# A change to a kernel

A Trainium2 kernel in Tile. Each change is traced through the code before it is run; then its result is given, and at the end why.

## The inputs

From the reference program:

~~~python
D_MODEL = 1024
BATCH = 1
SEQ = 256
DEPTH = 2
N_MIXERS = 2
HEAD_DIM = 128
GDN_HEADS = D_MODEL // HEAD_DIM
GDN_CONV = 4
GDN_CHUNK = 64
NSA_Q_HEADS = D_MODEL // HEAD_DIM
NSA_KV_HEADS = NSA_Q_HEADS // 4
CMP_LEN = 32
CMP_STRIDE = 16
SLC_BLOCK = 64
SLC_TOPK = 16
WINDOW = 512
NSA_Q_BLOCK = 64
MEM_TOKENS = 256
MEM_HEADS = 4
NUM_BUCKETS = 32
MAX_DISTANCE = 128
D_FF = ((8 * D_MODEL // 3 + 255) // 256) * 256
FFN_CONV = 3
MEM_WIDTH = MEM_HEADS * HEAD_DIM
MIX_WIDTH = D_MODEL + MEM_WIDTH
GDN_COLS = 4 * GDN_HEADS * HEAD_DIM + 2 * GDN_HEADS
NSA_KV_WIDTH = NSA_KV_HEADS * HEAD_DIM
NSA_COLS = NSA_Q_HEADS * HEAD_DIM + 6 * NSA_KV_WIDTH + 3 * NSA_Q_HEADS
N_GDN = (DEPTH + 1) // 2
N_NSA = DEPTH // 2
EPS = 1e-6
GRID_W = 64
CTX_LEN = 256
HEAD_DIM_2 = 64
ATTN_WIDTH = D_MODEL // 2
N_Q_HEADS = ATTN_WIDTH // HEAD_DIM_2
N_KV_HEADS = 2
Q_GROUP = N_Q_HEADS // N_KV_HEADS
KV_WIDTH = N_KV_HEADS * HEAD_DIM_2
ATTN_SCALE = HEAD_DIM_2 ** -0.5
Q_BLOCK = 128
N_MOD = 9
def setup_inputs(seed=0):
    out = dict(first_inputs(seed))
    for name, value in second_inputs(seed + 1).items():
        if name != "x":
            out[name + "_2"] = value
    return out
def setup_inputs(seed=0):
    import zlib
    import numpy as np
    out = dict(_drawn_inputs(seed))
    spreads = {}
    factors = {'norm_mix_w': 3.047,
     'norm_ffn_w': 2.767,
     'mem_norm_w': 8.0,
     'gdn_norm_w': 4.857,
     'nsa_cmp_pos_k': 8.0,
     'nsa_cmp_pos_v': 10.825,
     'ffn_conv_b': 4.04,
     'ctx_2': 5.216,
     'b_mod_2': 3.765,
     'qk_norm_g_2': 8.0,
     'pool_scale_2': 5.241,
     'v_norm_g_2': 5.536,
     'b_sp_2': 5.444,
     'rel_bias': 2.908}
    for name, (base, spread) in spreads.items():
        noise = np.random.default_rng([zlib.crc32(name.encode()), seed]).standard_normal(out[name].shape)
        drawn = base * np.exp(spread * noise) if base else spread * noise
        out[name] = __import__('jax').numpy.asarray(drawn.astype(out[name].dtype))
    for name, factor in factors.items():
        out[name] = (out[name] * factor).astype(out[name].dtype)
    return out
~~~

## The kernel

This version passes the check below. Parts that the changes do not touch are left out, as marked.

~~~python
# ... lines 1 to 6 stand in the diff
from concourse import mybir
from concourse._compat import with_exitstack
F32 = mybir.dt.float32
F32R = mybir.dt.float32r
BF16 = mybir.dt.bfloat16
AF = mybir.ActivationFunctionType
OP = mybir.AluOpType
AX = mybir.AxisListType
P = 128
D = 1024
S = 256
KD = D // P
DFF = 2816
NFC = DFF // 256
EPS = 1e-6
NEG = -1.0e30
C_ID, C_TRIU, C_FLIP, C_MASK, C_ROPE, C_POOL = 0, 128, 256, 384, 544, 800
C_END = C_POOL + 2048
def shape_constants():
# ... lines 26 to 44 left out
    for g, w in enumerate((2, 4, 8, 16)):
# ... lines 46 to 63 left out
def interleave(gens, width):
    gens, live = list(gens), []
    while gens or live:
        while gens and len(live) < width:
            live.append(gens.pop(0))
        for g in list(live):
            if next(g, live) is live:
                live.remove(g)
def play(gens):
    for g in gens:
        next(g, None)
def pipeline(items, first, second, ahead):
    done = []
    for i in range(len(items) + ahead):
        if i < len(items):
            done.append(first(*items[i]))
        if i >= ahead:
            second(*items[i - ahead], done[i - ahead])
class Cols:
# ... lines 83 to 85 left out
    def finish(self):
        while self.rest:
            self.rest.pop(0)()
# ... lines 89 to 92 left out
class Ahead:
    def __init__(self, load):
        self.load, self.w = load, None
    def start(self):
        if self.w is None:
            self.w = self.load()
        return self.w
class Net:
    def __init__(self, ctx, tc, a, out):
        self.ctx, self.tc, self.nc, self.a, self.out = ctx, tc, tc.nc, a, out
        pool = lambda name, **k: ctx.enter_context(tc.tile_pool(name=name, **k))
        self.cst = pool("cst", bufs=1)
        self.wp = pool("wp", bufs=3)
        self.pg = pool("pg", bufs=20)
        self.scp = pool("scp", bufs=8)
        self.sm = pool("sm", bufs=4)
        self.mp = pool("mp", bufs=2)
# ... lines 110 to 116 stand in the diff
        self.n += 1
        t = self.pg.tile([P, 1024], dt, tag="pg", name=f"{name}{self.n}")
        n = int(np.prod(shape))
        return t[:, :n] if len(shape) == 1 else view(t[:, :n], shape)
    def sc(self, dt=F32):
        self.n += 1
        return self.scp.tile([P, 512], dt, tag="sc", name=f"sc{self.n}")
    def small(self, tag, n, bufs=None):
        self.n += 1
        return self.sm.tile([P, n], F32, tag=tag, name=f"{tag}{self.n}", bufs=bufs)
    def bank(self, tag="ps"):
        self.n += 1
        return self.ps.tile([P, 512], F32, tag=tag, bufs=7 if tag == "ps" else 1, name=f"{tag}{self.n}")
    def cols(self, name):
        mk = lambda s: [self.page(name + s, (4, S), F32R) for _ in range(2)]
        return Cols(mk("h"), mk("l"))
    def first_constants(self):
# ... lines 134 to 139 left out
        self.pick = self.cst.tile([P, 34], F32, name="pick")
        nc.vector.memset(self.pick, 0.0)
        nc.vector.memset(self.pick[:, 1::2], 1.0)
# ... lines 143 to 161 left out
        ps = self.bank()
        self.tr(ps[:, :r], t[:r], self.ident[:r, :r])
        nc.vector.tensor_copy(self.vec[:, c0:c0 + r], ps[:, :r])
    def constants(self):
# ... lines 166 to 171 left out
        for i, group in enumerate([
# ... lines 173 to 185 left out
    def w(self, src, shape, pages=False):
# ... lines 187 to 192 left out
        for i, x in enumerate(srcs):
            self.nc.sync.dma_start(rv[i * q:(i + 1) * q], x)
        if pages:
            hi, lo = ([self.page("w", (1024,), F32R) for _ in range(2)] for _ in range(2))
# ... lines 197 to 202 left out
            with self.held():
                self.nc.scalar.activation(hi[i], rh, AF.Copy)
            for j in range(2):
                c = slice(j * m // 2, (j + 1) * m // 2)
                self.nc.vector.tensor_tensor(lo[i][:, c], rh[:, c], hi[i][:, c].bitcast(F32), op=OP.subtract)
        hi, lo = ([y for x in xs for y in ([x[:, k * n:(k + 1) * n] for k in range(kk // 2)])] for xs in (hi, lo))
        return list(zip(hi, lo))
    def wk(self, w, k, sl=slice(None)):
        return w[k][0][:, sl], w[k][1][:, sl]
    def split(self, hi, lo, src):
        self.nc.scalar.activation(hi, src, AF.Copy)
        self.nc.vector.tensor_tensor(lo, src, hi.bitcast(F32), op=OP.subtract)
    def held(self):
        return nullcontext() if self.hold is None else self.tc.issue_after(self.hold)
    def mm(self, *a, **k):
# ... lines 218 to 232 stand in the diff
        mm(out, l[0], r[1], start=False, stop=False)
        mm(out, l[1], r[0], start=False, stop=stop)
    def rstd(self, ss, n, scale, tag):
        r = self.small(tag, n)
        self.nc.vector.tensor_scalar(r, ss, scale, EPS, op0=OP.mult, op1=OP.add)
        self.nc.gpsimd.tensor_tensor(r, r, self.mhalf[:, :n], op=OP.pow)
        return r
    def sumsq(self, x):
        ss = self.small("ss", 2)
        for c in range(2):
            self.nc.scalar.activation(self.sc(BF16), x[:, c * 512:(c + 1) * 512], AF.Square, scale=1.0 / 32,
                                      accum_out=ss[:, c:c + 1])
        return ss
    def sumsq4(self, x, out):
        junk = self.sc()
# ... lines 248 to 255 left out
    def norm_t(self, x, t, outs, ss=None, later=False):
        nc = self.nc
        r = self.row_rstd(self.sumsq(x) if ss is None else ss)
        tok = slice(t * P, (t + 1) * P)
        xn = [self.sc() for _ in range(2)]
        nc.vector.tensor_scalar(xn[0], x[:, :512], r, None, op0=OP.mult)
        nc.scalar.activation(xn[1], x[:, 512:], AF.Copy, scale=r)
        if later:
            queue = self.soon if later == "soon" else outs[0][2].rest
            queue.append(lambda: self.norm_cols(xn, tok, outs))
        else:
            self.norm_cols(xn, tok, outs)
    def norm_cols(self, xn, tok, outs):
        nc = self.nc
        for b in range(2):
            ps = view(self.transpose4([xn[b][:, k * P:(k + 1) * P] for k in range(4)]), (4, P))
            for gain, shift, o in outs:
                tmp = view(self.sc(), (4, P))
                for i in range(4):
                    k = 4 * b + i
                    g, f = gain[:, k:k + 1], 0.0 if shift is None else shift[:, k:k + 1]
# ... lines 277 to 283 left out
    def transpose4(self, ins):
        ps = self.bank()
        for i, x in enumerate(ins):
# ... lines 287 to 299 left out
    def feature_steps(self, src, c0, n, h, consume):
        for g in range(n // 256):
            w = self.wcols(src, c0 + g * 256, 256)
            ps = self.bank()
            for f in range(2):
# ... lines 305 to 307 left out
                yield
    def feature_rows(self, *args):
        for _ in self.feature_steps(*args):
# ... lines 311 to 314 left out
    def token_steps(self, src, c0, h, consume, w=None, halves=False):
        w = self.w512(src, c0) if w is None else w
        for t in range(2):
            ps = self.bank()
            for k in range(KD):
                self.mm3(ps, h.k(k, slice(t * P, (t + 1) * P)), w[k // 4][k % 4], k == 0, k == KD - 1)
                if halves and k == 3:
                    yield
            consume(t, ps)
            yield
    def token_rows(self, *args):
        for _ in self.token_steps(*args):
            pass
    def tail_rows(self, src, c0, n, h):
        nc = self.nc
        hw = (n + 512) // 2
        banks = [[self.bank() for _ in range(2)] for _ in range(2)]
# ... lines 332 to 349 left out
    def down(self, *args, **kwargs):
        for _ in self.down_steps(*args, **kwargs):
            pass
    def down_steps(self, nk, wsrc, lhs, done, streams=1, ahead=None, between={}, steps=()):
        acc = {}
        pend = []
        def half(i, w, hs, t, s, c):
            h = hs[s][t]
            for k in range(2):
                cs = slice(c * 512, (c + 1) * 512)
                self.mm3(acc[s, t][c], (h[0][:, k], h[1][:, k]), self.wk(w, k, cs),
                         i == 0 and k == 0, i == nk - 1 and k == 1)
        def run(i, w, hs, t):
            for s in range(streams):
                if i == 0:
                    acc[s, t] = [self.bank("fill" if s and t and c else "ps") for c in range(2)]
                for c in range(2):
                    half(i, w, hs, t, s, c)
                    yield
        for i in range(nk):
            w = self.w(wsrc(i), [2, D], i == nk - 1)
# ... lines 371 to 382 stand in the diff
        for s in range(streams):
            for c in range(2):
                for p in pend:
                    if self.soon and c and p is pend[-2]:
                        self.soon.pop()()
                    half(*p, 1, s, c)
                    yield
            if s == 0:
                done(0, 1, acc[0, 1])
        self.late = [lambda s=s, t=t: done(s, t, acc[s, t]) for s in range(1, streams) for t in range(2)]
    def rows2(self, i, wsrc):
# ... lines 394 to 400 stand in the diff
        hid = [[pages[(s * NFC + g) // 2][:, (s * NFC + g) % 2 * 512:][:, :512] for g in range(NFC)] for s in range(n)]
        early, turns = {}, []
        if n == 1:
            w = first.start()
            vb = [self.bank() for _ in range(2)]
            for t in range(2):
                ps = self.bank()
                for g in range(2):
                    self.xs(w[g], hs[0], t, ps[:, g * S:(g + 1) * S])
                if not t:
                    self.step()
                    hs[0].finish()
                    self.step()
                else:
                    turns.pop(0)()
# ... lines 416 to 422 left out
                turns.append(turn)
            early = {0: vb[0], 1: vb[1]}
        for g in range(NFC):
            if g in between:
                with self.tc.issue_after(self.last):
                    between[g]()
            gates, vals, w = [None] * n, [None] * n, [None] * 2
            order = [(half, s) for half in range(2) for s in reversed(range(n))]
            if g == 0:
                order.sort(key=lambda x: -x[1])
            for half, s in order:
                if half and g in early:
                    vals[0] = early[g]
                    continue
                if w[half] is None:
                    w[half] = self.wcols(w_up, half * DFF + g * 256, 256)
                ps = self.bank()
                for f in range(2):
# ... lines 441 to 448 stand in the diff
                y = gates[s] = self.sc()
                if conv is None:
                    nc.scalar.activation(y, ps, AF.Silu)
                    continue
                cw, cb = conv
                for f in range(2):
                    tap = lambda j: self.v(cw, j * 22 + 2 * g + f, 1)
                    p_, y_ = ps[:, f * S:(f + 1) * S], y[:, f * S:(f + 1) * S]
                    nc.scalar.activation(y_, p_, AF.Identity, scale=tap(2), bias=self.v(cb, 2 * g + f, 1))
                    for j in (1, 0):
                        d = 2 - j
                        nc.vector.scalar_tensor_tensor(y_[:, d:], p_[:, :S - d], tap(j), y_[:, d:],
                                                       op0=OP.mult, op1=OP.add)
                nc.scalar.activation(y, y, AF.Silu)
            for s in range(n):
                self.behind = nc.vector.tensor_tensor(hid[s][g], vals[s], gates[s], op=OP.mult).ins
        def lhs(s, i):
            hi, lo = self.sc(F32R), self.sc(F32R)
            self.split(hi, lo, hid[s][i])
            hi, lo = view(hi, (2, S)), view(lo, (2, S))
# ... lines 469 to 475 stand in the diff
            m = self.page("m")
            self.nc.sync.dma_start(m, self.a["mem"][0, t * P:(t + 1) * P])
            self.norm_t(m, t, [(self.v("mem_norm_w", layer * 8, 8), None, h)], None, True)
        return h
    def mem_kv(self, layer, h):
        nc = self.nc
        km, vm = self.page("km", (4, S)), self.page("vm", (2, 512))
        src = self.a["mem_w_kv"][layer]
        keys = self.feature_steps(src, 0, 512, h,
                                  lambda f0, ps: nc.scalar.activation(km[:, f0:f0 + 2], view(ps, (2, S)), AF.Copy))
        def steps():
            yield from keys
            yield from self.token_steps(src, 512, h, lambda t, ps: nc.scalar.activation(vm[:, t], ps, AF.Copy))
        return (km, vm), steps()
    def mem_attend(self, qm, kv):
        nc = self.nc
        km, vm = kv
        out = [self.page("mo", (2, 4, P), F32R) for _ in range(2)]
        def unit(t, hp):
# ... lines 495 to 499 left out
            yield
# ... lines 501 to 503 left out
            yield
# ... lines 505 to 511 left out
    def softmax(self, s):
        nc = self.nc
        _, a, n = s.shape
# ... lines 515 to 523 left out
    def gdn(self, h, first):
        nc, a = self.nc, self.a
        mm = self.mm
        tt, ts, stt = nc.vector.tensor_tensor, nc.vector.tensor_scalar, nc.vector.scalar_tensor_tensor
        src = a["gdn_w_in"][0]
        G = 4
# ... lines 530 to 533 left out
        def zgate(c, w=None, halves=False):
            z.append(self.page("z", (2, 512)))
            return self.token_steps(src, 3 * D + c * 512, h, lambda t, ps: nc.scalar.activation(
                z[c][:, t], ps, AF.Silu), w, halves)
        play([zgate(0, first.start())] * 2)
# ... lines 539 to 572 left out
        def conv_steps(j, nm):
            dst = [self.page(nm, (8, P)) for _ in range(2)]
            def conv(f0, ps):
# ... lines 576 to 585 left out
            return dst, self.feature_steps(src, j * D, D, h, conv)
# ... lines 587 to 589 left out
        def unit(n, hg):
            heads = range(hg * G, hg * G + G)
            hs = slice(hg * G, hg * G + G)
# ... lines 593 to 604 left out
            for i, (d_, p_) in enumerate(zip(four(dec), four(pd))):
                ts(d_, p_, gc[:, u0 + i:u0 + i + 1], 0.0, op0=OP.subtract, op1=OP.min)
            nc.scalar.activation(dec, dec, AF.Exp)
            for i, d_ in enumerate(four(dec)):
                stt(d_, d_, c[:, u0 + i:u0 + i + 1], self.triu, op0=OP.mult, op1=OP.mult)
            yield
# ... lines 611 to 617 left out
            if n == 0:
                tt(kT[n][:, hs], blk(tk), bc(kd[:, us], 2, P), op=OP.mult)
            yield
# ... lines 621 to 624 left out
            yield
            tv = self.transpose4([vT[n][:, i] for i in heads])
            tt(vT[n][:, hs], blk(tv), bc(nk[:, us], 2, P), op=OP.mult)
        def levels():
# ... lines 629 to 652 left out
            yield
            for lev in range(1, 5):
# ... lines 655 to 662 left out
                yield
# ... lines 664 to 669 left out
                yield
# ... lines 671 to 683 left out
            yield
# ... lines 685 to 694 left out
            yield
            xs = []
            for n in range(2):
# ... lines 698 to 701 left out
                xs.append(self.sc())
# ... lines 703 to 706 left out
            yield
# ... lines 708 to 721 left out
        hm.rest.pop(0)()
# ... lines 723 to 737 left out
        mix = [[self.page("mix", (8, P), F32R) for _ in range(2)] for _ in range(2)]
        hgs = [(hg, range(hg * G, hg * G + G)) for hg in range(2)]
        def chunk(n):
            ys, st = {}, None
            if n:
# ... lines 743 to 748 left out
                yield
# ... lines 750 to 755 left out
            yield
# ... lines 757 to 765 left out
            for hg, heads in hgs:
# ... lines 767 to 779 left out
                yield
        def output(n, hg):
# ... lines 782 to 791 left out
            yield
# ... lines 793 to 797 left out
        for _ in chunk(0):
# ... lines 799 to 803 left out
    def nsa_load(self):
        nc, a = self.nc, self.a
        tab, hot = self.rows = self.page("tab"), self.page("hot")
# ... lines 807 to 809 left out
    def nsa_bias(self):
        nc, a = self.nc, self.a
        self.bias = []
        tab, hot = self.rows
        ps = self.bank()
# ... lines 815 to 818 left out
        self.rows = []
        for i in range(3):
# ... lines 821 to 823 left out
            self.rows.append(r)
    def nsa_flip(self, i):
        o = self.page("bias")
        for j in range(2):
            sl = slice(j * 512, (j + 1) * 512)
            ps = self.bank()
            self.mm(ps, self.flip, self.rows[i][:, sl], start=True, stop=True)
            self.nc.scalar.activation(o[:, sl], ps, AF.Copy)
        self.bias.append(view(o, (8, P)))
    def compress(self, kc, pos, w1, w2, feature_major, o):
# ... lines 834 to 841 left out
        yield
        ps = self.bank()
        for hf in range(2):
# ... lines 845 to 847 left out
            for l in range(16):
                j = l % 4
                self.mm(ps[32 * j:32 * j + 32, :P], flat[:, hf * 16 + l], raw[:, l],
                                 start=hf == 0 and l < 4, stop=hf == 1 and l >= 12, tile_position=(0, 32 * j))
# ... lines 852 to 855 left out
        yield
        ps = self.bank()
# ... lines 858 to 860 left out
        yield
        ps = self.bank()
# ... lines 863 to 871 left out
    def nsa(self, h, first):
        nc, a = self.nc, self.a
        mm = self.mm
# ... lines 875 to 878 left out
        w = first.start()
        for t in range(2):
            if t:
                self.step()
                h.finish()
                self.step()
# ... lines 885 to 893 left out
        ck, cv = (self.compress(kcv[:, i], self.v("nsa_cmp_pos_" + x, 0, 32), a["nsa_cmp_w1_" + x][0],
                                a["nsa_cmp_w2_" + x][0], not i, o) for i, (x, o) in enumerate((("k", kc), ("v", vc))))
# ... lines 896 to 904 left out
        gates, qm = self.tail_rows(src, 2560, 24, h)
        gates = gates.rearrange("p t c -> p (t c)")
        nc.scalar.activation(gates, gates, AF.Exp, scale=-1.0)
        ts(gates, gates, 1.0, None, op0=OP.add)
        nc.vector.reciprocal(gates, gates)
        gates = view(gates, (2, 8, 3))
        bias = self.bias
        qT = [self.page("q", (4, S)) for _ in range(2)]
# ... lines 913 to 916 left out
        def unit(t, g):
            tok = slice(t * P, (t + 1) * P)
            nk = (t + 1) * P
            hs = slice(4 * g, 4 * g + 4)
            gt = gates[:, t, hs]
            if t:
                pr = [self.page("p", (4, nk)) for _ in range(2)]
# ... lines 924 to 928 left out
            for i in range(4):
# ... lines 930 to 939 left out
                if i == 1:
                    yield
# ... lines 942 to 946 left out
            tt(pc[:, :, 0:7], pcs[:, :, 0:7], bias[1 - t][:, hs, 31:P:16], op=OP.add)
            tt(pc[:, :, 7:15], pcs[:, :, 7:15], bias[2 - t][:, hs, 15:P:16], op=OP.add)
# ... lines 949 to 969 left out
            yield
            if mix[t] is None:
                mix[t] = [self.page("mix", (8, P), F32R) for _ in range(2)]
# ... lines 973 to 975 left out
            pend, first = (vc[:, g], pt[:15]), True
            po = None
            for j in range(2):
                for k in range(t + 1):
# ... lines 980 to 982 left out
                    if first:
                        po = self.bank()
                    mm(po, *pend, start=first, stop=False)
                    pend, first = (vt[:, j, k, g * P:(g + 1) * P], pt), False
                    yield
            mm(po, *pend, start=False, stop=True)
            self.split(mix[t][0][:, hs], mix[t][1][:, hs], view(po, (4, P)))
        for _ in queries(0):
# ... lines 991 to 995 left out
        return mix, mo, {i: lambda x=x: play(x) for i, x in enumerate(
            [[C, m2, m3, C], [m2, m3, C, E], [m3, E], [E, E, E, E, E]])}
    def mixed(self, layer, mix, mo, done, ahead, between={}):
        order = (4, 5, 0, 1, 2, 3)
        def lhs(s, i):
# ... lines 1001 to 1005 left out
        self.down(6, lambda i: self.rows2(order[i], self.a["w_out"][layer]), lhs, done, 1, ahead, between)
    def residual(self, rows, then, gates=None, scale=1.0):
        nc = self.nc
        def done(s, t, banks):
            ss = self.small("ss", 2)
            for c in range(2):
                cs = slice(c * 512, (c + 1) * 512)
                x = rows[s][t][:, cs]
                if gates is None:
                    nc.vector.tensor_tensor(x, x, banks[c], op=OP.add)
                else:
                    tmp = self.sc()
                    nc.vector.tensor_tensor(tmp, banks[c], gates[s][:, cs], op=OP.mult)
                    nc.vector.scalar_tensor_tensor(x, tmp, scale, x, op0=OP.mult, op1=OP.add)
                nc.scalar.activation(self.sc(BF16), x, AF.Square, scale=1.0 / 32, accum_out=ss[:, c:c + 1])
            then(s, t, ss)
        return done
    def norm_after(self, x, mods, gates=None, scale=1.0):
        out = []
        def then(s, t, ss):
            if not out:
                out.append(self.cols("h"))
            self.norm_t(x[t], t, [(*mods(), out[0])], ss, t == 1 or "soon")
        return out, self.residual([x], then, gates, scale)
    def block1(self):
        nc, a = self.nc, self.a
        self.x = [self.cst.tile([P, D], F32, name=f"x{t}") for t in range(2)]
        x = self.x
        load = lambda t: nc.sync.dma_start(x[t], a["x"][0, t * P:(t + 1) * P])
        load(0)
        self.first_constants()
        first = Ahead(lambda: self.w512(a["gdn_w_in"][0], 3 * D))
        first.start()
        load(1)
        h = self.cols("h")
        for t in range(2):
            self.norm_t(x[t], t, [(self.v("norm_mix_w", 0, 8), None, h)], None, t == 1)
# ... lines 1043 to 1049 stand in the diff
        h2, done = norm_to("norm_mix_w", 8)
        n0 = self.nsa_ahead()
        self.ffn(h, a["ffn_w_up"][0], a["ffn_w_down"][0], done, ("ffn_conv_w0", "ffn_conv_b0"), f0, n0,
                 {0: self.nsa_load, 3: self.nsa_bias, **{6 + i: lambda i=i: self.nsa_flip(i) for i in range(3)}})
        mix, mo, rest = self.nsa(h2[0], n0)
        h, done = norm_to("norm_ffn_w", 8)
        self.mixed(1, mix, mo, done, f1, rest)
        fin = self.bcast(a["final_norm_w"], self.page("fin"))
        out = []
        def final(s, t, ss):
            r = self.row_rstd(ss)
            nc.vector.scalar_tensor_tensor(x[t], x[t], r, fin, op0=OP.mult, op1=OP.mult)
            if not out:
                out.append(self.cols("h"))
            self.norm_t(x[t], t, [(*self.mods(0, 0, 0), out[0])], None, t == 1 or "soon")
        self.ffn(h, a["ffn_w_up"][1], a["ffn_w_down"][1], self.residual([x], final), ("ffn_conv_w1", "ffn_conv_b1"), f1, None,
# ... lines 1066 to 1072 stand in the diff
        cv = self.cc.rearrange("p k (r j) -> p k r j", j=2)
        for j, n in enumerate(("c_2", "c_ctx_2")):
            nc.scalar.activation(cv[:, :, :, j], bc(self.v(n, 0, 8), 2, 16), AF.Silu)
        self.modd = [self.dr.tile([2, 9 * D], F32, name=f"mod{i}") for i in range(2)]
        self.modc = [self.cst.tile([P, 2 - i, 72], F32, name=f"modc{i}") for i in range(2)]
    def mod_rows(self, layer, groups):
        nc, a = self.nc, self.a
        w = a["w_mod_2"][layer]
        blocks = [(g, 4 if g < 4 else 2, k0) for g in groups for k0 in range(0, KD, 1 if g < 4 else 2)]
        raws = []
        def load():
            g, nb, k0 = blocks[len(raws)]
            self.n += 1
            kk = 4 // nb
            raws.append(view(self.mp.tile([P, 2048], F32, tag="mraw", name=f"mraw{self.n}"), (kk, nb * 512)))
            nc.sync.dma_start(raws[-1], w[k0 * P:(k0 + kk) * P, g * 2048:g * 2048 + nb * 512].rearrange(
                "(k p) c -> p k c", p=P))
        load()
        for n, (g, nb, k0) in enumerate(blocks):
            if n + 1 < len(blocks):
                load()
            if k0 == 0:
                ps = self.bank("fill")
            kk = 4 // nb
            for k in range(kk):
                for j in range(nb):
                    self.mm(ps[32 * j:32 * j + 32], self.cc[:, k0 + k], raws[n][:, k, j * 512:(j + 1) * 512],
                            start=k0 + k == 0, stop=k0 + k == KD - 1, tile_position=(0, 32 * j))
            if k0 + kk == KD:
# ... lines 1102 to 1108 stand in the diff
        raws = []
        def load():
            j, k0 = blocks[len(raws)]
            self.n += 1
            raws.append(view(self.mp.tile([P, 2048], F32, tag="mraw", name=f"mraw{self.n}"), (2, D)))
            nc.sync.dma_start(raws[-1], w[k0 * P:(k0 + 2) * P, j * D:(j + 1) * D].rearrange("(k p) c -> p k c", p=P))
        load()
        for n, (j, k0) in enumerate(blocks):
            if n + 1 < len(blocks):
                load()
            if k0 == 0:
                self.n += 1
                sums = [self.page("sum")]
                if layer == 0 and j < 5:
                    sums.append(self.mp.tile([P, D], F32, tag="sum", bufs=1, name=f"sum{self.n}"))
            for k in range(2):
                for i, x in enumerate(sums):
                    c = self.cc[:, k0 + k, i:i + 1]
                    if k0 + k == 0:
                        nc.vector.tensor_scalar(x, raws[n][:, k], c, None, op0=OP.mult)
                    else:
                        nc.vector.scalar_tensor_tensor(x, raws[n][:, k], c, x, op0=OP.mult, op1=OP.add)
                if k or len(sums) > 1:
# ... lines 1132 to 1145 stand in the diff
        nb = len(js) * D // n
        np_, ni, c0 = 32 * nb, n // P, js[0] * D
        self.n += 1
        m = self.mp.tile([P, 512], F32, tag="mb", name=f"mb{self.n}")[:np_, :n]
        nc.sync.dma_start(m, bass.AP(tensor=bm.tensor, offset=bm.offset + c0, ap=[[n, nb], [0, 32], [1, n]]))
        nc.vector.tensor_tensor(m, ps[:np_, :n], m, op=OP.add)
        for b in range(nb):
            if (c0 + b * n) // D % 3 == 2:
                nc.sync.dma_start(self.modd[layer][:, c0 + b * n:c0 + (b + 1) * n], m[32 * b:32 * b + 2])
        yield
        ps = self.bank("fill")
        for i in range(ni):
            self.tr(ps[:, i * P:i * P + np_], m[:, i * P:(i + 1) * P], self.ident[:np_, :np_])
        for c in range(2 - layer):
            o = self.modc[layer][:, c, c0 // P:c0 // P + nb * ni].rearrange("p (b i) -> p i b", i=ni)
            nc.vector.tensor_copy(o, view(ps[:, :ni * P], (ni, 4, 32))[:, :, :nb, c])
            for j in js:
                if j % 3 == 1:
                    s = self.modc[layer][:, c, 8 * j:8 * j + 8]
                    nc.vector.scalar_tensor_tensor(s, s, 1.0, self.v("norm_g_2", layer * 24 + (j // 3) * 8, 8),
                                                   op0=OP.add, op1=OP.mult)
        yield
    def mods(self, layer, j, c=0):
        o = self.modc[layer][:, c]
        return o[:, (3 * j + 1) * 8:(3 * j + 2) * 8], o[:, 3 * j * 8:(3 * j + 1) * 8]
    def gate(self, layer, j, c=0):
        return self.bcast(self.modd[layer][c, j * D:(j + 1) * D], self.page("gate"))
# ... lines 1173 to 1175 left out
    def mixer_a(self, hs, first, out):
        h = hs[0]
        nc, a = self.nc, self.a
        mm = self.mm
# ... lines 1180 to 1211 left out
        def rotate(x, n, t, j, out):
            o, y = (view(self.sc()[:, :n * 64], (n, 64)) for _ in range(2))
# ... lines 1214 to 1228 left out
        def keys_in(s, t):
            ps = self.bank()
            self.xs(wkv, hs[1 - s], t, ps[:, :S])
# ... lines 1232 to 1244 left out
        def rows(w, t):
# ... lines 1246 to 1249 left out
        wq = first.start()
        wkv = self.wcols(src, 512, 256)
        wp = self.w512(src, 768)
        pool_in = lambda t: nc.scalar.activation(pl[:, t], rows(wp, t), AF.Copy)
        qb, kb = rows(wq, 0), keys_in(1, 0)
        h.finish()
        self.late[0]()
        q2 = [queries(0, qb)]
        ks = [keys(1, 0, kb)]
        pool_in(0)
        self.late[1]()
        qb = rows(wq, 1)
        avg = [self.page("avg", (4, S)) for _ in range(2)]
        for k in range(2):
            nc.sync.dma_start(avg[k], view(a["cst"][:, C_POOL + k * 1024:C_POOL + (k + 1) * 1024], (4, S)))
        hs[1].rest.pop(0)()
# ... lines 1266 to 1272 stand in the diff
            ps = self.bank()
            for k in range(2):
                mm(ps[:, :S], pl[:, k, g * P:(g + 1) * P], avg[k][:, g], start=k == 0, stop=k == 1)
            m = self.sc()
            hold.append(nc.scalar.activation(m[:, :S], ps[:, :S], AF.Copy).ins)
            return m
        def pool_out(g, m):
            ps = self.bank()
            mm(ps[:, :S], pw[:, g * P:(g + 1) * P], m[:, :S], start=True, stop=True)
            sc = self.v("pool_scale_2", g, 1)
            for t in range(2):
                hi, lo, p_ = mix[t][0][:, 4 + g], mix[t][1][:, 4 + g], ps[:, t * P:(t + 1) * P]
# ... lines 1285 to 1291 stand in the diff
        pool_out(0, ms[0])
        kb1 = keys_in(0, 1)
        ms.append(pooled(3))
        pool_out(1, ms[1])
        pool_out(2, ms[2])
        pool_out(3, ms[3])
        self.hold = hold[-1]
        d = out(mix)
        ks.append(keys(1, 1, kb))
# ... lines 1301 to 1311 stand in the diff
            for j in range(2):
                mm(ps[j], qT[64 * j:64 * j + 64, i, t * P:(t + 1) * P], kT[64 * j:64 * j + 64], start=True, stop=True)
            ps = [self.softmax(view(x, (1, 512)))[:, 0] for x in ps]
            yield
            pts = []
            for p in ps:
                tp = self.transpose4([p[:, k * P:(k + 1) * P] for k in range(4)])
                pts.append(self.sc())
                nc.scalar.activation(pts[-1], tp, AF.Copy)
            yield
            po = self.bank()
            for k in range(4):
                for j in range(2):
                    mm(po[64 * j:64 * j + 64, :P], vt[:, k, 64 * j:64 * j + 64], pts[j][:, k * P:(k + 1) * P],
                       start=k == 0, stop=k == 3)
            self.split(mix[t][0][:, i], mix[t][1][:, i], po[:, :P])
        A, B, C, E, F, G, H, I = (attend(t, i) for t in range(2) for i in range(4))
        play([A, d, B, d, A, C, d, B, A, E, d, C, B, F, E, C, G, E])
        play([F, d, G, d, F, H, d, G, F, I, d, H, G, I, H, I])
        for _ in d:
            pass
    def mixer_c(self, h, first):
        nc, a = self.nc, self.a
        mm = self.mm
        src = a["w_in_c_2"][0]
        mix = [[self.page("mix", (8, P), F32R) for _ in range(2)] for _ in range(2)]
        v = [self.page("v") for _ in range(2)]
        for c in range(2):
            rows = self.token_steps(src, D + c * 512, h, lambda t, ps: nc.scalar.activation(
                v[t][:, c * 512:(c + 1) * 512], ps, AF.Gelu_apprx_tanh), None if c else first.start())
            next(rows)
            if not c:
                self.step()
# ... lines 1345 to 1350 stand in the diff
            nc.vector.tensor_scalar(v[t], v[t], r, None, op0=OP.mult)
        def mul(f0, ps):
            u = self.sc()
            nc.scalar.activation(u, ps, AF.Gelu_apprx_tanh)
            ps = self.bank()
            for f in range(2):
                for t in range(2):
                    mm(ps[:, t * S + f * P:t * S + (f + 1) * P], v[t][:, (f0 + f) * P:(f0 + f + 1) * P],
                       wsT[:, f0 + f], start=True, stop=True)
            m = self.sc()
            for f in range(2):
                pv = lambda x: view(x, (2, 2, P))[:, :, f]
                nc.vector.scalar_tensor_tensor(pv(m), pv(ps), self.v("v_norm_g_2", f0 + f, 1),
                                               bc(bsp[:, (f0 + f) * P:(f0 + f + 1) * P], 1, 2),
                                               op0=OP.mult, op1=OP.add)
# ... lines 1366 to 1371 left out
    def mixer_c_load(self):
# ... lines 1373 to 1375 left out
    def mixer_c_consts(self):
# ... lines 1377 to 1381 left out
    def ctx_load(self):
        self.step(99)
# ... lines 1384 to 1386 left out
            self.nc.sync.dma_start(self.ctxt[t], self.a["ctx_2"][0, t * P:(t + 1) * P])
    def ctx_rows(self, t):
        if t == 0:
            self.hc = self.cols("hc")
        self.norm_t(self.ctxt[t], t, [(*self.mods(0, 0, 1), self.hc)], None, True)
    def block2(self):
        nc, a = self.nc, self.a
        x = self.x
        rows, gates = [x], []
        outs = []
        def then0(s, t, ss):
            if len(outs) == s:
                outs.append(self.cols("h"))
            self.norm_t(rows[s][t], t, [(*self.mods(0, 1, s), outs[s])], ss, s == 1 or t == 1 or "soon")
        def norm_to(gate, scale, mods):
# ... lines 1402 to 1413 stand in the diff
            i = (i + 2) % 4
            if i < 2:
                return [wo[(4 * j + 2 * i) * 64:(4 * j + 2 * i + 2) * 64].rearrange("(k p) c -> p k c", p=64)
                        for j in range(2)]
            return self.rows2(i, wo)
        up, dn = a["ffn_w13_2"], a["ffn_w2_2"]
        f01, f10, f11 = (self.ffn_ahead(w) for w in (up[0, 1], up[1, 0], up[1, 1]))
        mc = Ahead(lambda: self.w512(a["w_in_c_2"][0], D, True))
# ... lines 1422 to 1430 stand in the diff
        def store(s, t, ss):
            for c in range(2):
                cs = slice(c * 512, (c + 1) * 512)
                nc.sync.dma_start(self.out[0, t * P:(t + 1) * P, cs], x[t][:, cs])
        last = []
        def middle():
            self.step(99)
            last.append(self.gate(1, 8))
        self.ffn(h, up[1, 1], dn[1, 1], self.residual([x], store, last, 0.5), None, f11, middle=middle)
_INS = ['x', 'mem', 'rel_bias', 'norm_mix_w', 'norm_ffn_w', 'final_norm_w', 'mem_norm_w', 'mem_w_kv', 'w_out',
        'gdn_w_in', 'gdn_conv_w', 'gdn_a_log', 'gdn_dt_bias', 'gdn_norm_w', 'nsa_w_in', 'nsa_cmp_pos_k',
        'nsa_cmp_w1_k', 'nsa_cmp_w2_k', 'nsa_cmp_pos_v', 'nsa_cmp_w1_v', 'nsa_cmp_w2_v', 'ffn_w_up', 'ffn_conv_w',
        'ffn_conv_b', 'ffn_w_down', 'c_2', 'ctx_2', 'c_ctx_2', 'w_mod_2', 'b_mod_2', 'norm_g_2', 'ffn_w13_2',
        'ffn_w2_2', 'w_in_a_2', 'qk_norm_g_2', 'pool_w_2', 'pool_scale_2', 'w_out_a_2', 'w_in_c_2', 'v_norm_g_2',
        'w_sp_2', 'b_sp_2', 'w_out_c_2']
# ... lines 1446 to 1454 left out
def build(arrays):
    import concourse.bacc as _bacc
# ... lines 1457 to 1464 left out
def kernel(**inputs):
    from concourse.bass_utils import run_bass_kernel_spmd as _run
# ... lines 1467 to 1470 left out
~~~

## The check

Each version is built for the chip and then run in the instruction-level simulator with its race detector on. The run must end, and the outputs must be finite and agree with the reference within bounds. A version can fail by a data race, a semaphore race, a deadlock, NaN or inf, wrong values, a read of memory that it has not written, or a refusal by the build. The simulator fills memory that was never written with NaN and refuses most reads of bytes that still belong to an earlier tile. Tile gives a tile its slot at its first write; tiles of one tag take their slots in the order in which the code first writes them, while other ready work may be reordered; a deadlock over slots is found when the kernel is built. The race detector takes semaphore waits and drains, with what follows from them, as order. Queue order serves between TensorE's matmuls and transposes, except in the row-tile case below; on another engine it does not order a compute instruction's write after an earlier compute instruction's read, whatever the distance. It also counts as data races, when nothing orders them, two engines on one PSUM bank and 32-partition quadrant, reads included; two matmuls from different row tiles of one tiling mode into one bank and quadrant; and two Pool instructions in which different Q7 cores both read or both write the same 16 partitions, the cores being counted from each operand's start partition. A wait on an engine's compute instruction covers its earlier compute instructions. Most reads of SBUF or PSUM bytes last written under another tensor's name are refused, padding included.

## Change 1, to the kernel above

~~~diff
--- before.py
+++ after.py
@@ -1,6 +1,5 @@
 import math
 from contextlib import ExitStack, nullcontext
-from itertools import chain
 import numpy as np
 import concourse.bass as bass
 import concourse.tile as tile
@@ -110,7 +109,7 @@
         self.ps = pool("ps", bufs=8, space=bass.MemoryType.PSUM)
         self.dr = pool("dr", bufs=1, space=bass.MemoryType.DRAM)
         self.n = 0
-        self.fill = self.behind = None
+        self.fill, self.sums, self.behind = [], [], None
         self.soon = []
         self.hold = None
     def page(self, name, shape=(1024,), dt=F32):
@@ -218,15 +217,14 @@
         self.last = self.nc.tensor.matmul(*a, **k).ins
     def tr(self, *a, **k):
         self.last = self.nc.tensor.transpose(*a, **k).ins
-    def step(self, n=1):
-        if self.fill is not None:
-            with self.tc.issue_after(self.last), self.tc.issue_after(self.behind or self.last):
-                for _ in range(n):
-                    next(self.fill, None)
-    def steps(self):
-        while True:
-            self.step()
-            yield
+    def step(self, n=1, queue=None):
+        queue = self.fill if queue is None else queue
+        with self.tc.issue_after(self.last), self.tc.issue_after(self.behind or self.last):
+            while n and queue:
+                if next(queue[0], queue) is queue:
+                    queue.pop(0)
+                else:
+                    n -= 1
     def mm3(self, out, l, r, start, stop):
         mm = self.mm
         mm(out, l[0], r[0], start=start, stop=False)
@@ -371,12 +369,14 @@
             hs = [lhs(s, i) for s in range(streams)]
             yield from run(i, w, hs, 0)
             if i in steps:
-                self.step()
+                self.step(1, self.sums if streams > 1 else None)
             pend.append((i, w, hs))
             if i in between:
                 between[i]()
             if 0 < i < nk - 2:
                 yield from run(*pend.pop(0), 1)
+                if i in steps and streams > 1:
+                    self.step(1, self.sums)
             if ahead is not None and i == nk - 3:
                 ahead.start()
         done(0, 0, acc[0, 0])
@@ -394,7 +394,8 @@
         return wsrc[i * 256:(i + 1) * 256].rearrange("(k p) c -> p k c", p=P)
     def ffn_ahead(self, w_up):
         return Ahead(lambda: [self.wcols(w_up, DFF + g * 256, 256, True) for g in range(2)])
-    def ffn(self, hs, w_up, w_down, done, conv=None, first=None, ahead=None, between={}, middle=None, steps=()):
+    def ffn(self, hs, w_up, w_down, done, conv=None, first=None, ahead=None, between={}, middle=None, steps=(),
+            down_between={}, down_steps=()):
         nc = self.nc
         n = len(hs)
         pages = [self.page("hid") for _ in range((n * NFC + 1) // 2)]
@@ -441,8 +442,8 @@
                     self.ws(w[half], hs[s], f, ps[:, f * S:(f + 1) * S])
                     if turns:
                         turns.pop(0)()
-                    if g in steps:
-                        self.step()
+                    if g in steps and (n > 1 or f):
+                        self.step(1, self.sums)
                 if half:
                     vals[s] = ps
                     continue
@@ -469,7 +470,7 @@
             return [(hi[:, :, t * P:(t + 1) * P], lo[:, :, t * P:(t + 1) * P]) for t in range(2)]
         if middle is not None:
             middle()
-        self.down(NFC, lambda i: self.rows2(i, w_down), lhs, done, n, ahead)
+        self.down(NFC, lambda i: self.rows2(i, w_down), lhs, done, n, ahead, down_between, down_steps)
     def mem_norm(self, layer):
         h = self.cols("mem")
         for t in range(2):
@@ -1043,7 +1044,7 @@
         def norm_to(name, o):
             return self.norm_after(x, lambda: (self.v(name, o, 8), None))
         mix, mo, rest = self.gdn(h, first)
-        self.fill = self.mod_rows(0, range(1))
+        self.fill.append(self.mod_rows(0, range(1)))
         f0, f1 = (self.ffn_ahead(a["ffn_w_up"][i]) for i in range(2))
         h, done = norm_to("norm_ffn_w", 0)
         self.mixed(0, mix, mo, done, f0, rest)
@@ -1066,7 +1067,7 @@
                  {0: self.ctx_load, 2: lambda: self.ctx_rows(0), 4: lambda: self.hc.finish(), 5: lambda: self.ctx_rows(1),
                   7: lambda: self.hc.finish()})
         self.h = out[0]
-        self.fill = chain(self.mod_sums(0, range(2, 9)), self.mod_sums(1, range(2)))
+        self.sums += [self.mod_sums(0, range(2, 9)), self.mod_sums(1, range(2))]
     def mod_init(self):
         nc = self.nc
         self.cc = self.cst.tile([P, KD, 32], F32, name="cc")
@@ -1102,7 +1103,7 @@
                 yield from self.mod_out(layer, ps, range(2 * g, 2 * g + nb // 2), 512)
             else:
                 yield
-    def mod_sums(self, layer, js):
+    def mod_sums(self, layer, js, later=False):
         nc = self.nc
         w = self.a["w_mod_2"][layer]
         blocks = [(j, k0) for j in js for k0 in range(0, KD, 2)]
@@ -1132,14 +1133,18 @@
                     yield
             if k0 + 2 < KD:
                 continue
-            yield
-            ps = self.bank("fill")
-            for i, x in enumerate(sums):
-                for b in range(4):
-                    self.mm(ps[32 * b:32 * b + 32, :256], self.pick[:, 1 - i:33 - i],
-                            x[:, b * 256:(b + 1) * 256], start=i == 0, stop=i == len(sums) - 1,
-                            tile_position=(0, 32 * b))
-            yield from self.mod_out(layer, ps, (j,), 256)
+            if later:
+                self.fill.append(self.mod_sum_out(layer, j, sums))
+                continue
+            yield
+            yield from self.mod_sum_out(layer, j, sums)
+    def mod_sum_out(self, layer, j, sums):
+        ps = self.bank("fill")
+        for i, x in enumerate(sums):
+            for b in range(4):
+                self.mm(ps[32 * b:32 * b + 32, :256], self.pick[:, 1 - i:33 - i], x[:, b * 256:(b + 1) * 256],
+                        start=i == 0, stop=i == len(sums) - 1, tile_position=(0, 32 * b))
+        yield from self.mod_out(layer, ps, (j,), 256)
     def mod_out(self, layer, ps, js, n):
         nc = self.nc
         bm = self.a["b_mod_2"][layer]
@@ -1266,7 +1271,6 @@
         q2.append(queries(1, qb))
         kb = keys_in(1, 1)
         pool_in(1)
-        self.fill = chain(self.mod_rows(1, (3,)), self.mod_sums(1, range(2, 6)), self.mod_rows(1, (4,)))
         mix = [[self.page("mix", (8, P), F32R) for _ in range(2)] for _ in range(2)]
         hold = []
         def pooled(g):
@@ -1285,7 +1289,6 @@
                 nc.scalar.activation(hi, p_, AF.Copy, scale=sc)
                 nc.vector.scalar_tensor_tensor(lo, p_, sc, hi.bitcast(F32), op0=OP.mult, op1=OP.subtract)
         kb0 = keys_in(0, 0)
-        self.step()
         ms = [pooled(0), pooled(1)]
         hs[1].finish()
         ms.append(pooled(2))
@@ -1301,11 +1304,9 @@
         kc = [keys(0, 0, kb0)]
         put_queries(0, q2[0])
         kc.append(keys(0, 1, kb1))
-        self.step()
         play([d, d])
         put_keys(1, ks)
         put_queries(1, q2[1])
-        self.step()
         put_keys(0, kc)
         def attend(t, i):
             ps = [self.bank() for _ in range(2)]
@@ -1345,6 +1346,7 @@
                 h.finish()
                 self.step()
             play([rows])
+            self.step(2 * c)
         wsT, bsp = self.wsT, self.bsp
         for t in range(2):
             r = self.row_rstd(self.sumsq(v[t]))
@@ -1402,12 +1404,15 @@
             return self.norm_after(x, lambda: self.mods(*mods), [self.gate(*gate)], scale)
         ma = Ahead(lambda: self.w512(a["w_in_a_2"][0], 0, True))
         def middle():
-            self.step(99)
+            self.step(99, self.sums)
+            self.sums.append(self.mod_sums(1, range(2, 6), True))
+        def late():
+            self.step(99, self.sums)
             self.ctx_load()
             rows.append(self.ctxt)
             gates.extend(self.gates2())
         self.ffn([self.h, self.hc], a["ffn_w13_2"][0, 0], a["ffn_w2_2"][0, 0],
-                 self.residual(rows, then0, gates, 0.5), None, None, ma, {}, middle, range(1, NFC))
+                 self.residual(rows, then0, gates, 0.5), None, None, ma, {}, middle, range(1, NFC), {8: late}, range(8))
         wo = a["w_out_a_2"][0]
         lhs = lambda mix, i: [(m[0][:, 2 * i:2 * i + 2], m[1][:, 2 * i:2 * i + 2]) for m in mix]
         def wsrc(i):
@@ -1422,9 +1427,10 @@
         h, done = norm_to((0, 5), 1.0, (0, 2))
         self.mixer_a(outs, ma, lambda mix: self.down_steps(4, wsrc, lambda s, i: lhs(mix, (i + 2) % 4), done, 1, f01, steps=range(4)))
         h2, done = norm_to((0, 8), 0.5, (1, 0))
-        self.ffn(h, up[0, 1], dn[0, 1], done, None, f01, f10, steps=range(2, 7))
+        self.ffn(h, up[0, 1], dn[0, 1], done, None, f01, f10)
         h, done = norm_to((1, 2), 0.5, (1, 1))
-        self.ffn(h2, up[1, 0], dn[1, 0], done, None, f10, mc, steps=range(1, 3), between={2: self.mixer_c_load, 5: self.mixer_c_consts})
+        self.sums.append(self.mod_sums(1, range(6, 9), True))
+        self.ffn(h2, up[1, 0], dn[1, 0], done, None, f10, mc, steps=range(1, NFC), between={2: self.mixer_c_load, 5: self.mixer_c_consts})
         mix = self.mixer_c(h[0], mc)
         h, done = norm_to((1, 5), 1.0, (1, 2))
         self.down(4, lambda i: self.rows2(i, a["w_out_c_2"][0]), lambda s, i: lhs(mix, i), done, 1, f11)
~~~

### Trace

1. Hunks in order.
 - `chain` import removed.
 - `self.fill` becomes a list, `self.sums` a second list.
 - `step(n, queue)` drains a list of generators; `steps()` is removed.
 - `down_steps` steps `self.sums` when `streams > 1`, twice per trip for 0<i<nk-2.
 - `ffn` gains `down_between` and `down_steps`, and steps `self.sums` where `n > 1 or f`.
 - `block1` appends to the two queues.
 - `mod_sums` gains `later`; its tail becomes `mod_sum_out` (PSUM tag "fill", bufs 1; tag "mb"; `modd`, `modc`).
 - `mixer_a` loses its fill chain and three `step()` calls; `mixer_c` gains `self.step(2 * c)`.
 - `block2` splits `middle` into `middle` and `late`, and queues `mod_sums(1, 2..5)` and `(1, 6..8)` with `later`.

2. Does `step` end correctly? `next(queue[0], queue) is queue` marks exhaustion and pops without counting; a yield lowers n. An empty queue stops the loop, and n=0 does nothing, so `self.step(2 * c)` at c=0 is empty. A generator in `sums` appends only to `fill`, a different list. Closed. Among printed lines no caller of `steps()` or `chain` remains; the omitted lines are not shown.

3. Are all modulation columns still produced? Layer 0: group 0 gives j=0,1 and the sums give j=2..8. Layer 1: j=0,1, then 2..5, then 6..8. The removed `mod_rows(1, (3,))` covered j=6,7 and `(4,)` covered j=8, which `mod_sums(1, range(6, 9), True)` replaces. Layer 1 has `sums` of one page; `self.pick[:, 1:33]` has 1.0 in its column 0, so row 0 of each block carries the column sum. No gap.

4. Does the first queue finish before `middle` appends? Layer 0, j=2..4: two yields per k pair over 4 blocks, 8, plus 1, plus 2 in `mod_out`: 11 each, 33. j=5..8: 4+1+2=7 each, 28. Layer 1, j=0,1: 14. Total 75. In the two-stream `ffn`, g=1..10 gives 2 halves × 2 streams × 2 f = 8 steps each, 80. It ends in the up loop, and `step(99, self.sums)` covers any remainder. These use "fill" before the down phase takes it.

5. Second queue: j=2..5 gives 4 yields per j, 16. Down has nk=11: i=0 gives one step, i=1..7 two each, 15 in total. `late` at i=8 finishes it. Each j appends `mod_sum_out(layer, j, sums)`; its arguments are bound at the call, so the later rebinding of `sums` does no harm.

6. `late` then calls `ctx_load`, whose first line is `self.step(99)`, now on `fill`. So four `mod_sum_out` run at i=8, each asking `bank("fill")` twice. But `acc[s, t] = [self.bank("fill" if s and t and c else "ps") ...]` gave that one slot to acc[1,1][1] at trip i=1, and its last reader is `done(1, 1)`, run as `self.late[1]()` in `mixer_a`. Is this a slot cycle? The new fill tile waits for `done(1, 1)`. That reads the accumulators, `gates[1]` (layer 0) and `ctxt`, and writes "sc" and "ss" tiles; none is produced by layer 1's `mod_sum_out`. The remaining accumulating matmuls into acc[1,1] do not need it either. TensorE order is chosen by the scheduler, which may move other ready work ahead.

7. Do `issue_after` edges close a cycle? Inside `step` the edges point from the fill instructions to the earlier `self.last` and `self.behind`. Afterwards `self.last` is a stalled fill instruction. The next user would be another `step` or `between`: `steps` is `range(8)`, so none follows in this down; the `step()` calls in `mixer_a` are the ones removed; calls in its `down_steps` find `fill` empty and come after `late[1]`. No edge leads from `done(1, 1)` back.

8. Pages: "pg" has 20. `w(..., pages)` takes 4 per 2048 elements per partition, so `w512` takes 8. At `ahead.start()` (i=8): hid pages left after lhs 0..8 are 4, 5 and 10, so 3; sums 4; ctxt and gates at most 2 each; ma 8: at most 19. After the hid pages go, outs[0] adds 4: at most 20, not counting the 4 that `w(..., pages)` takes in the last trip. Stream 1's columns are deferred: `s == 1` queues `norm_cols` on `rest`, first written after `late[1]`.

9. Can a page wait in `mixer_a` block `done(1, 1)`? Before `late[1]` the printed page write is `pl`. If an omitted page (lines 1180 to 1211) must wait, ma's 8 pages go after `rows(wq, 1)` and the `wp` work. That needs a PSUM bank: three accumulators on "ps" at most, plus qb, kb, wp and the second qb, equals 7 of 7. So an exit exists without the stalled fill work. The omitted lines could tighten this; the printed ones give no cycle.

10. Does the up phase fit? hid 11, `self.h` 4, `self.hc` 4, one "sum" page: 20. One sum page is alive at a time without `later`, and the extra "sum" of layer 0 is in pool `mp`. Unchanged there.

11. Third queue: 12 yields. `ffn` with n=1 skips half 1 for g=0,1 through `early`, so g=1 gives 1 step and g=2..10 two each, 19. It is exhausted in the up loop. Pages there: hid 6, h2 4, gate 1, the mixer-c pages taken as 2, sums 3: 16. In down: sums 3, mc 8, 2, gate 1, hid 2, then cols 4 as hid leaves: 18.

12. Are j=6,7 ready for `norm_to((1, 5), 1.0, (1, 2))`? `mixer_c` steps fill once, again after `h.finish()`, then `step(2)`: 4 yields. j=6 uses two, is popped, j=7 uses two; `modc` is written before the second yield. `mods(1, 2)` is evaluated later in `then`. j=8 stays queued until the last `middle`, whose `step(99)` precedes `gate(1, 8)`. Its one page adds to mix 4, f11 8, gate 1, cols 4: 18. `gate(1, 2)` and `gate(1, 5)` read `modd[1]` after the writes traced at i=8, through Tile's dependency tracking.

13. Engine rules: `mod_sum_out` moves the same instructions. Column tiles (0, 32b) write different quadrants, and the Trainium skill lets distinct quadrants of one bank be written independently, so the `start` flags do not clear one another. VectorE reads PSUM in `mod_out` after the matmuls by a tracked dependency.

14. Weighing: no certain fault follows. The riskiest new access is the `bank("fill")` request at i=8 while acc[1,1][1] holds the slot; it closes because `done(1, 1)` needs nothing from it and no later `step` hangs on the stalled `self.last`. The residual risk is a build-time slot deadlock through omitted page or scratch lines in `mixer_a`. The forecast is a pass.

Verdict before the run: it passes the check (chance of passing: 68 in 100).

### Result

The version passed the check.

## Why change 1 passed

A near version read memory that it had not written, or went out of bounds:

~~~text
RuntimeError: Attempt to read data for sbuf tensor modc1_296 (id: 49) accessed memory that's uninitialized
~~~

From that version to this one:

~~~diff
--- before.py
+++ after.py
@@ -1347,5 +1347,5 @@
                 self.step()
             play([rows])
-            self.step(c)
+            self.step(2 * c)
         wsT, bsp = self.wsT, self.bsp
         for t in range(2):
~~~

The place most easily broken is the count of `step` calls in `mixer_c`. `self.mod_sums(1, range(6, 9), True)` computes the sums but leaves their output to `mod_sum_out` generators that it queues on `fill`. `mod_out` yields twice, and the columns of `modc` are written between its first and second yield. The call `norm_to((1, 5), 1.0, (1, 2))` reads `mods(1, 2)`: shift columns 48 to 55 from j=6 and scale columns 56 to 63 from j=7. Both generators must therefore reach their second yield, which takes four counted steps; popping an exhausted generator costs none.

At c=0 `mixer_c` steps twice, once before and once after `h.finish()`, so j=6 is complete. `self.step(2 * c)` at c=1 pops it and takes both yields of j=7. The near version's `self.step(c)` gave three steps, so j=7 stopped at its first yield with columns 56 to 63 unwritten. The following `down` passes no `steps`, and the t=0 "soon" columns read the scale in it. The message names `modc1_296`, the layer 1 tile, as read uninitialized; that these are the columns is likely, since it gives none. The deciding rule, that unwritten bytes may as a rule not be read, comes from the check and the message; the counts come from the code.

On a chip. No chip run of this version is shown, and a pass in the simulator leaves that open.

The trace in hindsight. The forecast was right. Step 12 decided it: four yields bring j=6 and j=7 to their second yields before `mods(1, 2)` is read.

A statement in step 12 is false: "j=8 stays queued until the last `middle`". The prologue of the last `ffn` calls `self.step()` twice at t=0. The first pops j=7 and reaches j=8's first yield, the second reaches its second; `step(99)` then only pops the exhausted generator.

The page totals of steps 11 and 12 are also too low. `w = self.w(wsrc(i), [2, D], i == nk - 1)` passes `pages` in the last trip of each `down`, which takes four more "pg" pages that are still in use when the "soon" columns are first written. On the trace's own counts, 18 and 18 become 22 and 22 against 20 slots, so those columns may have to wait until pages are freed.

Steps 8, 9 and 11 rested on left-out lines: the pages of `w512`, `ctx_load`, `gates2`, `mixer_c_load` and the start of `mixer_a`. The pass settles the doubts over the "fill" slot and these pages: the build found no slot deadlock.

To carry over. When work is moved onto a generator queue that is advanced by counted steps, count the yields up to the write of each value and the steps taken before its first reader, with pops of exhausted generators costing no step.
